# A change to a kernel

A Trainium2 kernel in raw Bass. Each change is traced through the code before it is run; then its result is given, and at the end why.

## The reference

~~~python
import math
import jax
import jax.numpy as jnp
from jax import lax
import numpy as np
D_MODEL = 1024
BATCH = 1
SEQ = 512
DEPTH = 1
HEAD_DIM = 64
N_HEADS_SB = 8
N_HEADS_DIL = 8
D_SB = N_HEADS_SB * HEAD_DIM
D_DIL = N_HEADS_DIL * HEAD_DIM
D_MIX = D_SB + D_DIL
D_FF = 2816
DIL_CONFIGS = ((128, 1), (512, 4), (2048, 16))
BLOCK = 128
N_BUCKETS = 32
MAX_DISTANCE = 2048
N_MOD = 9
EPS = 1e-6
NEG_INF = -1e30
kernel_name = 'hybrid_stickbreak_dilated_macaron_adaln'
def rmsnorm(x, g):
    x32 = x.astype(jnp.float32)
    y = x32 * lax.rsqrt(jnp.mean(x32 * x32, axis=-1, keepdims=True) + EPS)
    return y.astype(x.dtype) * g
def modulate(x, g, shift, scale):
    return rmsnorm(x, g) * (1 + scale[:, None, :]) + shift[:, None, :]
def swiglu(h, w_gate, w_up, w_down):
    return (jax.nn.silu(h @ w_gate) * (h @ w_up)) @ w_down
def to_heads(a, n_heads):
    b, s, _ = a.shape
    return a.reshape(b, s, n_heads, HEAD_DIM).transpose(0, 2, 1, 3)
def from_heads(a):
    b, h, s, d = a.shape
    return a.transpose(0, 2, 1, 3).reshape(b, s, h * d)
def t5_causal_bucket(n):
    max_exact = N_BUCKETS // 2
    nf = np.maximum(n, 1).astype(np.float32)
    large = max_exact + (np.log(nf / max_exact) / math.log(MAX_DISTANCE / max_exact)
                         * (N_BUCKETS - max_exact)).astype(np.int32)
    large = np.minimum(large, N_BUCKETS - 1)
    return np.where(n < max_exact, n, large).astype(np.int32)
def stick_breaking_attention(q, k, v):
    b, h, s, dh = q.shape
    n_blk = s // BLOCK
    scale = dh ** -0.5
    key_pos = jnp.arange(s)
    def one_block(blk):
        qb = lax.dynamic_slice_in_dim(q, blk * BLOCK, BLOCK, axis=2)
        z = jnp.einsum('bhtd,bhsd->bhts', qb, k).astype(jnp.float32) * scale
        q_pos = blk * BLOCK + jnp.arange(BLOCK)
        causal = key_pos[None, :] < q_pos[:, None]
        log_not = jnp.where(causal, jax.nn.log_sigmoid(-z), 0.0)
        suffix = lax.cumsum(log_not, axis=3, reverse=True) - log_not
        w = jnp.where(causal, jnp.exp(jax.nn.log_sigmoid(z) + suffix), 0.0)
        return jnp.einsum('bhts,bhsd->bhtd', w.astype(v.dtype), v)
    out = lax.map(one_block, jnp.arange(n_blk))
    return out.transpose(1, 2, 0, 3, 4).reshape(b, h, s, dh)
def dilated_config(q, k, v, bias_table, window, dilation):
    b, h, s, dh = q.shape
    n_steps = window // dilation
    sub_len = s // dilation
    n_blk = -(-sub_len // BLOCK)
    pad = n_blk * BLOCK - sub_len
    def to_residue(a):
        a = a.reshape(b, h, sub_len, dilation, dh).transpose(0, 1, 3, 2, 4)
        a = jnp.pad(a, ((0, 0), (0, 0), (0, 0), (0, pad), (0, 0)))
        return a.reshape(b, h, dilation, n_blk, BLOCK, dh)
    def with_prev(a):
        prev = jnp.pad(a, ((0, 0), (0, 0), (0, 0), (1, 0), (0, 0), (0, 0)))[:, :, :, :-1]
        return jnp.concatenate([prev, a], axis=4)
    qr = to_residue(q)
    kb = with_prev(to_residue(k))
    vb = with_prev(to_residue(v))
    z = jnp.einsum('bhrnqd,bhrnkd->bhrnqk', qr, kb).astype(jnp.float32) * (dh ** -0.5)
    step = BLOCK + np.arange(BLOCK)[:, None] - np.arange(2 * BLOCK)[None, :]
    in_band = (step >= 0) & (step <= n_steps)
    has_prev = (np.arange(n_blk)[:, None, None] > 0) | (np.arange(2 * BLOCK)[None, None, :] >= BLOCK)
    valid = in_band[None] & has_prev
    bias = bias_table[t5_causal_bucket(np.arange(n_steps + 1) * dilation)]
    bias = bias[np.clip(step, 0, n_steps)].astype(jnp.float32)
    z = z + bias.transpose(2, 0, 1)[None, :, None, None]
    z = jnp.where(valid[None, None, None], z, NEG_INF)
    m = jnp.max(z, axis=-1, keepdims=True)
    e = jnp.exp(z - m)
    denom = jnp.sum(e, axis=-1)
    o = jnp.einsum('bhrnqk,bhrnkd->bhrnqd', e.astype(v.dtype), vb) / denom[..., None].astype(v.dtype)
    lse = m[..., 0] + jnp.log(denom)
    def from_residue(a):
        a = a.reshape(b, h, dilation, n_blk * BLOCK, a.shape[-1])[:, :, :, :sub_len]
        return a.transpose(0, 1, 3, 2, 4).reshape(b, h, s, a.shape[-1])
    return from_residue(o), from_residue(lse[..., None])[..., 0]
def dilated_attention(q, k, v, bias_table):
    outs, lses = [], []
    for window, dilation in DIL_CONFIGS:
        o, lse = dilated_config(q, k, v, bias_table, window, dilation)
        outs.append(o)
        lses.append(lse)
    alpha = jax.nn.softmax(jnp.stack(lses, axis=0), axis=0)
    return jnp.einsum('cbhs,cbhsd->bhsd', alpha.astype(q.dtype), jnp.stack(outs, axis=0))
def token_mixer(h, w_in, g_sb_out, g_dil_out, w_out, rel_bias):
    qkv = h @ w_in
    q_sb, k_sb, v_sb, q_dil, k_dil, v_dil = jnp.split(
        qkv, [D_SB, 2 * D_SB, 3 * D_SB, 3 * D_SB + D_DIL, 3 * D_SB + 2 * D_DIL], axis=-1)
    o_sb = stick_breaking_attention(to_heads(q_sb, N_HEADS_SB), to_heads(k_sb, N_HEADS_SB),
                                    to_heads(v_sb, N_HEADS_SB))
    o_dil = dilated_attention(to_heads(q_dil, N_HEADS_DIL), to_heads(k_dil, N_HEADS_DIL),
                              to_heads(v_dil, N_HEADS_DIL), rel_bias)
    o_sb = rmsnorm(o_sb, g_sb_out[:, None, :])
    o_dil = rmsnorm(o_dil, g_dil_out[:, None, :])
    o = jnp.concatenate([from_heads(o_sb), from_heads(o_dil)], axis=-1)
    return o @ w_out
def setup_inputs(seed: int = 0) -> dict:
    key = jax.random.key(seed)
    ks = jax.random.split(key, 20)
    f32 = jnp.float32
    def nrm(k, shape, scale):
        return jax.random.normal(k, shape, f32) * scale
    def gain(k, shape):
        return 1.0 + 0.05 * jax.random.normal(k, shape, f32)
    L, D = DEPTH, D_MODEL
    return {
        'x': nrm(ks[0], (BATCH, SEQ, D), 1.0),
        'c': nrm(ks[1], (BATCH, D), 1.0),
        'w_ada': nrm(ks[2], (L, D, N_MOD * D), 0.5 * D ** -0.5),
        'b_ada': nrm(ks[3], (L, N_MOD * D), 0.02),
        'g_ffn1': gain(ks[4], (L, D)),
        'w1_gate': nrm(ks[5], (L, D, D_FF), D ** -0.5),
        'w1_up': nrm(ks[6], (L, D, D_FF), D ** -0.5),
        'w1_down': nrm(ks[7], (L, D_FF, D), D_FF ** -0.5),
        'g_mix': gain(ks[8], (L, D)),
        'w_in': nrm(ks[9], (L, D, 3 * D_MIX), D ** -0.5),
        'g_sb_out': gain(ks[10], (L, N_HEADS_SB, HEAD_DIM)),
        'g_dil_out': gain(ks[11], (L, N_HEADS_DIL, HEAD_DIM)),
        'w_out': nrm(ks[12], (L, D_MIX, D), D_MIX ** -0.5),
        'rel_bias': nrm(ks[13], (N_BUCKETS, N_HEADS_DIL), 0.5),
        'g_ffn2': gain(ks[14], (L, D)),
        'w2_gate': nrm(ks[15], (L, D, D_FF), D ** -0.5),
        'w2_up': nrm(ks[16], (L, D, D_FF), D ** -0.5),
        'w2_down': nrm(ks[17], (L, D_FF, D), D_FF ** -0.5),
        'g_final': gain(ks[18], (D,)),
    }
def reference(x, c, w_ada, b_ada, g_ffn1, w1_gate, w1_up, w1_down, g_mix, w_in, g_sb_out,
              g_dil_out, w_out, rel_bias, g_ffn2, w2_gate, w2_up, w2_down, g_final):
    for l in range(DEPTH):
        mod = (jax.nn.silu(c) @ w_ada[l] + b_ada[l]).reshape(c.shape[0], N_MOD, D_MODEL)
        sh1, sc1, gt1, sh2, sc2, gt2, sh3, sc3, gt3 = [mod[:, i] for i in range(N_MOD)]
        h = modulate(x, g_ffn1[l], sh1, sc1)
        x = x + 0.5 * gt1[:, None, :] * swiglu(h, w1_gate[l], w1_up[l], w1_down[l])
        h = modulate(x, g_mix[l], sh2, sc2)
        x = x + gt2[:, None, :] * token_mixer(h, w_in[l], g_sb_out[l], g_dil_out[l], w_out[l], rel_bias)
        h = modulate(x, g_ffn2[l], sh3, sc3)
        x = x + 0.5 * gt3[:, None, :] * swiglu(h, w2_gate[l], w2_up[l], w2_down[l])
    return rmsnorm(x, g_final)
_drawn_inputs = setup_inputs
def setup_inputs(seed=0):
    import zlib
    import numpy as np
    out = dict(_drawn_inputs(seed))
    spreads = {}
    factors = {'g_ffn1': 7.683, 'g_mix': 3.881, 'g_sb_out': 26.643, 'g_dil_out': 26.973, 'g_ffn2': 7.951}
    for name, (base, spread) in spreads.items():
        noise = np.random.default_rng([zlib.crc32(name.encode()), seed]).standard_normal(out[name].shape)
        drawn = base * np.exp(spread * noise) if base else spread * noise
        out[name] = jnp.asarray(drawn.astype(out[name].dtype))
    for name, factor in factors.items():
        out[name] = (out[name] * factor).astype(out[name].dtype)
    return out
~~~

## The kernel

This version passes the check below. Parts that the changes do not touch are left out, as marked.

~~~python
import numpy as np
import concourse.bass as bass
from concourse import mybir
from contextlib import ExitStack
SEQ, D, D_FF, DH = 512, 1024, 2816, 64
P = 128
KC = D // P
FC = D_FF // P
NB = SEQ // P
PAIRS = 8
N_SB = 4
D_GRP = 512
EPS = 1e-6
NEG = -1e30
PACK = sum(SEQ - P * j for j in range(NB))
ROW = 640
ADA_FIRST, ADA_COLS = 8, 256
ADA_BLOCKS = 9 * D // ADA_COLS
ARENA = 2 * FC * SEQ
SLOT = 2048
def build(nc, x, c, w_ada, b_ada, g_ffn1, w1_gate, w1_up, w1_down, g_mix, w_in, g_sb_out, g_dil_out, w_out,
          rel_bias, g_ffn2, w2_gate, w2_up, w2_down, g_final, masks, onehot, bias_rows, bias_copies, out):
    f32, f32r, i32 = mybir.dt.float32, mybir.dt.float32r, mybir.dt.int32
    ALU = mybir.AluOpType
    ACT = mybir.ActivationFunctionType
    ds = bass.ds
    ctx = ExitStack()
    with ctx:
        def sb(name, shape, dt=f32):
            return ctx.enter_context(nc.sbuf_tensor(name, shape, dt))
        def sem(name):
            return ctx.enter_context(nc.semaphore(name))
        xT = sb("xT", [P, KC * SEQ])
        hh = sb("hh", [P, KC, SEQ], f32r)
        hl = sb("hl", [P, KC, SEQ], f32r)
        w_raw = sb("w_raw", [P, 2 * SLOT])
        w_hi = sb("w_hi", [P, 2 * SLOT], f32r)
        w_lo = sb("w_lo", [P, 2 * SLOT], f32r)
        ada = sb("ada", [P, 8, ADA_COLS])
        ada_acc = sb("ada_acc", [P, 2, ADA_COLS])
        sumsq = sb("sumsq", [P, NB])
        tmp = sb("tmp", [P, 5, SEQ])
        ident = sb("ident", [P, P])
        ones = sb("ones", [P, P])
        vecs = sb("vecs", [P, 120])
# ... lines 46 to 49 left out
        eps = sb("eps", [P, 2])
# ... lines 51 to 55 left out
        at = [0]
        def place(name, shape, dt=f32):
            size = 4 * int(np.prod(shape[1:]))
            assert at[0] + size <= 4 * ARENA
            at[0] += size
            return nc.alloc_sbuf_tensor_at(name, shape, dt, offset=arena_at + at[0] - size)
# ... lines 62 to 68 left out
        at[0] = 0
        guh = place("guh", [P, FC * SEQ], f32r)
        gul = place("gul", [P, FC * SEQ], f32r)
        at[0] = 0
# ... lines 73 to 79 left out
        E = [place("E0", [P, PACK]), place("E1", [P, PACK])]
        mh = [place("mh0", [P, PACK], f32r), place("mh1", [P, PACK], f32r)]
        ml = [place("ml0", [P, PACK], f32r), place("ml1", [P, PACK], f32r)]
        maskm = place("maskm", [P, 5, P])
        maskr = place("maskr", [P, 4, P], f32r)
        halves = maskm[:, 4, :]
        at[0] = 0
        o_nat = place("o_nat", [P, NB, D])
        sil = [tmp[:, 0, :], tmp[:, 1, :]]
        gut = [tmp[:, 2, :], tmp[:, 3, :]]
        ssum = tmp[:, 4, :]
        adaf = ada[:, :, :].rearrange("p t n -> p (t n)")
        tbl = [adaf[:, SEQ * n:SEQ * n + SEQ] for n in range(2)]
        ident_r, ntri, nones, negm = (maskr[:, n, :] for n in range(4))
        ps = ctx.enter_context(nc.psum_tensor("ps", [P, 8, SEQ], f32))
        def bank(n):
            return ps[:, n, :]
        B_Y, B_MOD, B_ST = (4, 5), 6, 7
        B_MOD0 = (4, 5, 6)
        B_Z, B_O, B_P = (0, 3), 6, 7
        B_OUT = (7, 0, 1, 2, 4, 5, 3, 6)
        def two(ap, b0):
            return [(ap[:, 0:512], bank(b0)),
                    (ap[:, 512:1280].rearrange("p (b n) -> p b n", b=2), ps[:, b0 + 1:b0 + 3, 0:384])]
        OFF = [0, 512, 896, 1152]
        PB = [(0, 0), (1, 0), (2, 0), (2, 256)]
        WID = [SEQ - P * j for j in range(NB)]
# ... lines 107 to 122 left out
        s_sq, s_ssum, s_stat, s_ln, s_rstd = (sem(n) for n in ("s_sq", "s_ssum", "s_stat", "s_ln", "s_rstd"))
        s_t, s_hh, s_hl = (sem(n) for n in ("s_t", "s_hh", "s_hl"))
        s_gate, s_sil, s_up, s_gu, s_guh, s_gul = (sem(n) for n in ("s_gate", "s_sil", "s_up", "s_gu", "s_guh", "s_gul"))
        s_half, s_y, s_xn = sem("s_half"), sem("s_y"), sem("s_xn")
# ... lines 127 to 131 left out
        s_tbl = [sem("s_tbl0"), sem("s_tbl1")]
        s_zt, s_nm, s_ex, s_rd, s_pn = (sem(n) for n in ("s_zt", "s_nm", "s_ex", "s_rd", "s_pn"))
        s_osq, s_ost, s_oln, s_ors, s_ot, s_oh, s_ol = (
            sem(n) for n in ("s_osq", "s_ost", "s_oln", "s_ors", "s_ot", "s_oh", "s_ol"))
        s_copies, s_ident = sem("s_copies"), sem("s_ident")
        s_fy, s_ft, s_fo, s_out = sem("s_fy"), sem("s_ft"), sem("s_fo"), sem("s_out")
        N_FFN1, N_DOWN1, N_OUT, N_FFN2, N_DOWN2 = 0, 11, 19, 21, 32
        GB, DB = FC // 2, KC
        ADA_LOOP = ADA_BLOCKS - ADA_FIRST
        ADA_DOWN = ADA_LOOP - 2 * GB
        H0 = 2 * N_SB
        Y_OUT, Y_FFN2 = KC, 2 * KC
        def X(ch):
            return xT[:, SEQ * ch:SEQ * ch + SEQ]
        def part(t, n):
            return t[:, OFF[n]:OFF[n] + WID[n]]
        block = ctx.enter_context(nc.Block())
        @block.sync
        def _(sp):
            wv = w_ada[0].rearrange("(t p) n -> p t n", p=P)
            def load_first(b):
                for m in range(2):
                    sp.dma_start(ada0[b][:, :, m, :], wv[:, :, m * D + P * b:m * D + P * b + P]).then_inc(s_ada0[b], 16)
            def load_ada(n):
                for e, free in enumerate((s_adah, s_adap)):
                    sp.wait_ge(free, n + 1)
                    sp.dma_start(ada[:, 4 * e:4 * e + 4, :], wv[:, 4 * e:4 * e + 4, ds((n + ADA_FIRST) * ADA_COLS, ADA_COLS)]
                                 ).then_inc(s_adal[e], 16)
            def load(name, n, src):
                s = slots[name]
                sp.wait_ge(s["split"], n + 1)
                t, cols = src.shape[1], src.shape[2]
                dst = s["raw"][:, 0:t * cols].rearrange("p (t n) -> p t n", t=t)
                sp.dma_start(dst, src).then_inc(s["loaded"], 16)
            def load_ffn(f, wg, wu, wd, n0, n1):
                g = wg[0].rearrange("(t p) n -> p t n", p=P)
                u = wu[0].rearrange("(t p) n -> p t n", p=P)
                d = wd[0].rearrange("(t p) n -> p t n", p=P)
                if f == 0:
                    sp.wait_ge(s_masks, 16)
                    sp.dma_start(x_nat[:], x[0].rearrange("(b p) d -> p b d", p=P)).then_inc(s_x, 16)
                    load_first(0)
                    load("A", n0, g[:, :, 0:256])
                    load_first(1)
                    load("B", n0, u[:, :, 0:256])
                    for b in range(2, ADA_FIRST):
                        load_first(b)
                    sp.wait_ge(s_browc, 2)
                    sp.dma_start(bias_rows, brow[0:8, :]).then_inc(s_browd, 16)
                    load_ada(0)
                    load_ada(1)
                with sp.Fori(1 - f, GB) as i:
                    load("A", n0 + i, g[:, :, ds(i * 256, 256)])
                    if f == 0:
                        load_ada(2 * i)
                    load("B", n0 + i, u[:, :, ds(i * 256, 256)])
                    if f == 0:
                        load_ada(2 * i + 1)
                with sp.Fori(0, ADA_DOWN) as m:
                    load("A", n1 + m, d[:, 0:11, ds(m * P, P)])
                    load("B", n1 + m, d[:, 11:22, ds(m * P, P)])
                    if f == 0:
                        load_ada(m + 2 * GB)
                for m in range(ADA_DOWN, DB):
                    load("A", n1 + m, d[:, 0:11, m * P:m * P + P])
                    load("B", n1 + m, d[:, 11:22, m * P:m * P + P])
# ... lines 198 to 206 left out
            def load_table(h):
                src = bass.AP(tensor=bias_copies.tensor, offset=(h - H0) * P * ROW + P - 1, ap=[[ROW - 1, P], [1, SEQ]])
                sp.dma_start(tbl[h % 2], src).then_inc(s_tbl[h % 2], 16)
            sp.wait_ge(s_copies, 16)
            sp.wait_ge(s_adap, ADA_LOOP + 1)
            load_table(H0)
            load_table(H0 + 1)
            for p in range(N_SB, PAIRS):
# ... lines 215 to 217 left out
                if p > N_SB:
                    for h in (2 * p, 2 * p + 1):
                        sp.wait_ge(s_nm, h - H0 - 1)
                        load_table(h)
            for name in "qkv":
                sp.wait_ge(slots[name]["split"], PAIRS + 1)
            wo = w_out[0].rearrange("(t p) n -> p t n", p=P)
            with sp.Fori(0, 2) as i:
                load("A", N_OUT + i, wo[:, :, ds(i * 512, 256)])
                load("B", N_OUT + i, wo[:, :, ds(i * 512 + 256, 256)])
            load_ffn(1, w2_gate, w2_up, w2_down, N_FFN2, N_DOWN2)
            ov = out[0].rearrange("(b p) d -> p b d", p=P)
            for n in range(4):
                sp.wait_ge(s_fo, 2 * n + 2)
                sp.dma_start(ov[:, :, 256 * n:256 * n + 256], o_nat[:, :, 256 * n:256 * n + 256]).then_inc(s_out, 16)
            sp.wait_ge(s_out, 64)
        ADA_POOL, ADA_DVE = (0, 1, 3, 5), (2, 4, 6, 7)
        @block.gpsimd
        def _(pool):
            pool.sem_inc(s_adah, 1)
            pool.sem_inc(s_adap, 1)
            nc.gpsimd.memset(rel[:], 1.0).then_inc(s_rel1, 1)
            nc.gpsimd.memset(ones[:], 1.0).then_inc(s_ones, 1)
            nc.gpsimd.memset(eps[:, 0:1], EPS).then_inc(s_eps, 1)
            nc.gpsimd.memset(eps[:, 1:2], 1.0).then_inc(s_eps, 1)
            tt = nc.gpsimd.tensor_tensor
            def times_c(a, t, n):
                return tt(a, a, csil[:, t:t + n].unsqueeze(2).broadcast_to([P, n, ADA_COLS]), ALU.mult)
            pool.wait_ge(s_csil, 1)
            for n, b in enumerate(ADA_POOL):
                pool.wait_ge(s_ada0[b], 32)
                a = ada0[b][:, :, :, :].rearrange("p t m n -> p t (m n)")
                times_c(a, 0, KC).then_inc(s_adax, 1)
                pool.wait_ge(s_adax, 2 * n + 1)
                tt(a[:, 0:4, :], a[:, 0:4, :], a[:, 4:8, :], ALU.add).then_inc(s_adax, 1)
                pool.wait_ge(s_adax, 2 * n + 2)
                tt(a[:, 0:2, :], a[:, 0:2, :], a[:, 2:4, :], ALU.add).then_inc(s_sump, 1)
            with pool.Fori(0, ADA_LOOP // 2) as i:
                for r in range(2):
                    n = 2 * i + r
                    acc = ada_acc[:, r, :]
                    for e in range(2):
                        a = ada[:, 4 * e:4 * e + 4, :]
                        pool.wait_ge(s_adal[e], 16 * n + 16)
                        times_c(a, 4 * e, 4).then_inc(s_adac, 1)
                        pool.wait_ge(s_adac, 5 * n + 2 * e + 1)
                        tt(a[:, 0:2, :], a[:, 0:2, :], a[:, 2:4, :], ALU.add).then_inc(s_adac, 1)
                        pool.wait_ge(s_adac, 5 * n + 2 * e + 2)
                        if e == 0:
                            pool.wait_ge(s_adam, n + 1)
                            tt(acc, a[:, 0, :], a[:, 1, :], ALU.add).then_inc(s_adah, 1)
                    tt(a[:, 0, :], a[:, 0, :], a[:, 1, :], ALU.add).then_inc(s_adac, 1)
                    pool.wait_ge(s_adac, 5 * n + 5)
                    pool.wait_ge(s_adah, n + 2)
                    tt(acc, acc, a[:, 0, :], ALU.add).then_inc(s_adap, 1)
            def lo(name, p):
                s = slots[name]
                pool.wait_ge(s["his"], p + 1)
                tt(s["lo"], s["raw"], s["hi"].bitcast(f32), ALU.subtract).then_inc(s["split"], 1)
            for name in "qkv":
                lo(name, 0)
            pool.wait_ge(s_stat, 1)
            nc.gpsimd.memset(vph[:].bitcast(f32), 0.0).then_inc(s_vz, 1)
            nc.gpsimd.memset(vpl[:].bitcast(f32), 0.0).then_inc(s_vz, 1)
            with pool.Fori(1, PAIRS) as p:
                for name in "qkv":
                    lo(name, p)
            lo("B", N_FFN2)
        @block.scalar
        def _(act):
            fn = nc.scalar.activation
            def hi(name, n):
                s = slots[name]
                act.wait_ge(s["loaded"], 16 * n + 16)
                fn(s["hi"], s["raw"], ACT.Copy).then_inc(s["his"], 1)
            parts = [(b_ada[0].rearrange("(r n) -> r n", n=P), 0, 72), (c[0].rearrange("(r n) -> r n", n=P), 72, 8),
                     (g_ffn1[0].rearrange("(r n) -> r n", n=P), 80, 8), (g_mix[0].rearrange("(r n) -> r n", n=P), 88, 8),
# ... lines 295 to 297 left out
            for src, o, n in parts:
                act.dma_start(rows[o:o + n, :], src).then_inc(s_vec, 16)
            act.dma_start(maskf[:], masks[0]).then_inc(s_masks, 16)
            act.dma_start(oneh[0:33, :], onehot).then_inc(s_oneh, 16)
            act.wait_ge(s_rel1, 1)
            act.dma_start(rel[0:32, :], rel_bias).then_inc(s_oneh, 16)
            act.sem_inc(s_sil, 2)
            act.sem_inc(s_oln, 1)
            act.wait_ge(s_masks, 16)
            fn(ident[:], maskf[:], ACT.Copy).then_inc(s_ident, 1)
            act.wait_ge(s_eps, 2)
            act.wait_ge(s_vecs, 1)
            fn(csil[:], vecs[:, 72:80], ACT.Silu).then_inc(s_csil, 1)
            def rstd(k):
                if k == 0:
                    act.wait_ge(s_bcast, NB)
                else:
                    act.wait_ge(s_stat, k)
                fn(ssum, bank(B_ST), ACT.Ln, bias=eps[:, 0:1], scale=1.0 / D).then_inc(s_ln, 1)
                act.wait_ge(s_ln, k + 1)
                fn(ssum, ssum, ACT.Exp, scale=-0.5).then_inc(s_rstd, 1)
            act.wait_ge(s_x, 16)
            for b in range(NB):
# ... lines 321 to 323 left out
                fn(tmp[:, e:e + 2, :].rearrange("p a n -> p (a n)"), x_nat[:, b, :], ACT.Square,
                   accum_out=sumsq[:, b:b + 1]).then_inc(s_sumsq, 1)
            nc.scalar.preload_act_table_set("natural_log_exp_and_others")
            rstd(0)
            for ch in range(0, KC, 2):
                act.wait_ge(s_xt, ch + 1)
                fn(X(ch), bank(0), ACT.Copy).then_inc(s_xev[0], 1)
            def ada_product(n):
                b = ADA_DVE[n]
                act.wait_ge(s_ada0[b], 32)
                for t in range(KC):
                    last = fn(ada0[b][:, t, :, :], ada0[b][:, t, :, :], ACT.Copy, scale=csil[:, t:t + 1])
                last.then_inc(s_adav, 1)
            def modulated(k):
                if k > 0:
                    rstd(k)
                for ch in range(KC):
                    act.wait_ge(s_t, KC * k + ch + 1)
                    fn(hh[:, ch, :], tmp[:, ch % 4, :], ACT.Identity, bias=mod[:, 24 * k + ch:24 * k + ch + 1]).then_inc(s_hh, 1)
                    if k == 0 and ch == 0:
                        hi("B", N_FFN1)
                    if k == 0 and ch in (0, 1, 3, 4):
                        ada_product((ch + 1) // 2 if ch < 4 else 3)
            def square(k, ch, buf):
                act.wait_ge(s_xn, KC * (k - 1) + ch + 3)
                act.wait_ge(s_ssum, KC * (k - 1) + ch + 1)
                fn(gut[buf], xT[:, ds(ch * SEQ, SEQ)], ACT.Square).then_inc(s_sq, 1)
            def ffn(f, n0, n1):
                if f > 0:
                    hi("B", n0)
                modulated(2 * f)
                nc.scalar.preload_act_table_set("silu_and_others")
                with act.Fori(0, GB) as i:
                    j0 = 2 * i + FC * f
                    for r in range(2):
                        act.wait_ge(s_gate, j0 + r + 1)
                        if r == 1:
                            hi("A", n0 + i + 1)
                        act.wait_ge(s_gu, j0 + r + 1)
                        fn(sil[r], bank(r), ACT.Silu).then_inc(s_sil, 1)
                    for r in range(2):
                        act.wait_ge(s_gu, j0 + r + 3)
                        fn(guh[:, ds(i * 1024 + SEQ * r, SEQ)], gut[r], ACT.Copy).then_inc(s_guh, 1)
                    hi("B", n0 + i + 1)
                def down(m, r, last):
                    act.wait_ge(s_half, KC * f + m + 1)
                    if not last:
                        hi("A", n1 + m + 1)
                    else:
                        if f == 0:
                            hi("q", 0)
                            hi("k", 0)
                        nc.scalar.preload_act_table_set("natural_log_exp_and_others")
                    square(2 * f + 1, m, r)
                    if not last:
                        hi("B", n1 + m + 1)
                with act.Fori(0, 3) as i:
                    for r in range(2):
                        down(2 * i + r, r, False)
                down(6, 0, False)
                down(7, 1, True)
            hi("A", N_FFN1)
            ffn(0, N_FFN1, N_DOWN1)
            def evac_q(p):
                act.wait_ge(s_pq, p + 1)
                fn(qh[:], bank(B_P), ACT.Copy, scale=DH ** -0.5).then_inc(s_qh, 1)
            def evac_k(p):
                act.wait_ge(s_pk, p + 1)
                fn(kh[:], bank(B_O), ACT.Copy).then_inc(s_kh, 1)
            def evac_v(p, b=B_P):
                act.wait_ge(s_pv, p + 1)
                fn(vsb[:], bank(b), ACT.Copy).then_inc(s_vsb, 1)
            def evac_values(p):
                act.wait_ge(s_vt, p + 1)
                fn(vph[:, :, 0:3:2, :], by_token, ACT.Copy).then_inc(s_vh, 1)
            def stick_softplus(h, r):
                act.wait_ge(s_abs, h + 1)
                fn(E[r][:], E[r][:], ACT.Exp, scale=-1.0).then_inc(s_e, 1)
                act.wait_ge(s_e, h + 1)
                fn(E[r][:], E[r][:], ACT.Ln, bias=eps[:, 1:2]).then_inc(s_l, 1)
            def softplus_hi(h, r):
                act.wait_ge(s_sp, h + 1)
                fn(mh[r][:], E[r][:], ACT.Copy).then_inc(s_sph, 1)
# ... lines 407 to 413 left out
            def dil_exp(h, r):
                act.wait_ge(s_nm, h - H0 + 1)
                for n in range(NB):
                    last = fn(part(E[r], n), part(E[r], n), ACT.Exp, bias=stats[:, r, 1, n:n + 1],
                              accum_out=stats[:, r, 2, n:n + 1])
                last.then_inc(s_ex, 1)
            def dil_weights(h, r):
                act.wait_ge(s_tr, h + 1)
                for o, z in two(mh[r], B_Z[r]):
                    last = fn(o, z, ACT.Copy)
                last.then_inc(s_wh, 1)
            def out_square(p):
                act.wait_ge(s_avh, 2 * p + 2)
                fn(gut[0], bank(B_O), ACT.Square).then_inc(s_osq, 1)
            def out_rstd(p, b=B_P):
                act.wait_ge(s_ost, p + 1)
                fn(sil[1], bank(b), ACT.Ln, bias=eps[:, 0:1], scale=1.0 / DH).then_inc(s_oln, 1)
                act.wait_ge(s_oln, p + 2)
                fn(sil[1], sil[1], ACT.Exp, scale=-0.5).then_inc(s_ors, 1)
            def out_hi(p):
                act.wait_ge(s_ot, p + 2)
                fn(oTh[:, ds(p * SEQ, SEQ)], sil[0], ACT.Copy).then_inc(s_oh, 1)
# ... lines 436 to 491 left out
            for ch in range(KC):
                if ch in (1, 3, 5):
                    act.wait_ge(s_y, Y_OUT + ch + 1)
                    hi("ABA"[ch // 2], (N_OUT + 1, N_OUT + 1, N_FFN2)[ch // 2])
                square(2, ch, ch % 2)
            ffn(1, N_FFN2, N_DOWN2)
            rstd(3)
            for ch in range(KC):
                act.wait_ge(s_ft, ch + 1)
                fn(o_nat[:, :, P * ch:P * ch + P], bank(ch % 2).rearrange("p (b n) -> p b n", b=NB),
                   ACT.Copy).then_inc(s_fo, 1)
        @block.vector
        def _(dve):
            tt, stt = nc.vector.tensor_tensor, nc.vector.scalar_tensor_tensor
            def lo(name, n):
                s = slots[name]
                dve.wait_ge(s["his"], n + 1)
                tt(s["lo"], s["raw"], s["hi"].bitcast(f32), ALU.subtract).then_inc(s["split"], 1)
# ... lines 510 to 516 left out
            dve.wait_ge(s_vect, 1)
            nc.vector.tensor_copy(vecs[:], ps[:, 4, 0:120]).then_inc(s_vecs, 1)
            for b in range(NB):
                dve.wait_ge(s_sumsq, b + 1)
# ... lines 521 to 529 left out
            def add_squares(k, ch, buf):
                dve.wait_ge(s_sq, KC * (k - 1) + ch + 1)
                dve.wait_ge(s_ssum, KC * (k - 1) + ch + 1)
                tt(ssum, ssum, gut[buf], ALU.add).then_inc(s_ssum, 1)
            def ada_first(n):
                dve.wait_ge(s_adav, n + 1)
                a = ada0[ADA_DVE[n]][:, :, :, :].rearrange("p t m n -> p t (m n)")
                tt(a[:, 0:4, :], a[:, 0:4, :], a[:, 4:8, :], ALU.add).then_inc(s_sumv, 1)
                dve.wait_ge(s_sumv, 2 * n + 1)
                tt(a[:, 0:2, :], a[:, 0:2, :], a[:, 2:4, :], ALU.add).then_inc(s_sumv, 1)
            def mod_first(ch):
                dve.wait_ge(s_mod0, ch + 1)
                tt(mod[:, ch:ch + KC + 1:KC], ps[:, B_MOD0[ch % 3], 0:2], vecs[:, ch:ch + KC + 1:KC], ALU.add).then_inc(s_modv0, 1)
                dve.wait_ge(s_modv0, ch + 1)
                stt(amp[:, ch:ch + 1], mod[:, KC + ch:KC + ch + 1], 1.0, vecs[:, 80 + ch:81 + ch], ALU.add, ALU.mult).then_inc(s_amp0, 1)
                dve.wait_ge(s_amp0, ch + 1)
            def ada_vec(n, col):
                dve.wait_ge(s_adam, n + 3)
                o = 2 * ADA_FIRST + 2 * n
                tt(mod[:, ds(o, 2)], ps[:, B_MOD, col:col + 2], vecs[:, ds(o, 2)], ALU.add).then_inc(s_modv, 1)
            def amplitude(k, count):
                stt(amp[:, KC * k:KC * k + KC], mod[:, 24 * k + 8:24 * k + 16], 1.0, vecs[:, 80 + 8 * k:88 + 8 * k],
                    ALU.add, ALU.mult).then_inc(s_amp, 1)
                dve.wait_ge(s_amp, count)
            def gate_of(k, factor, count):
                nc.vector.tensor_scalar(hgate[:, KC * k:KC * k + KC], mod[:, 24 * k + 16:24 * k + 24], factor, None,
                                        ALU.mult).then_inc(s_amp, 1)
                dve.wait_ge(s_amp, count)
            def modulated(k):
                dve.wait_ge(s_rstd, k + 1)
                def h_lo(ch):
                    dve.wait_ge(s_hh, KC * k + ch + 1)
                    stt(hl[:, ch, :], tmp[:, ch % 4, :], mod[:, 24 * k + ch:24 * k + ch + 1], hh[:, ch, :].bitcast(f32),
                        ALU.add, ALU.subtract).then_inc(s_hl, 1)
# ... lines 564 to 585 left out
            def residual(y, ch, b, buf, k, g, last):
                dve.wait_ge(s_y, y + 1)
                xs = xT[:, ds(ch * SEQ, SEQ)]
                stt(xs, bank(b), hgate[:, ds(ch + KC * g, 1)], xs, ALU.mult, ALU.add).then_inc(s_xn, 1)
                if not last:
                    add_squares(k, ch, buf)
            def ffn(f, n0, n1):
                modulated(2 * f)
                dve.wait_ge(s_browd, 16)
                with dve.Fori(0, GB) as i:
                    j0 = 2 * i + FC * f
                    if f == 0:
                        ada_vec(2 * i, 0)
                    lo("A", n0 + i + 1)
                    for r in range(2):
                        dve.wait_ge(s_sil, j0 + r + 3)
                        dve.wait_ge(s_up, j0 + r + 1)
                        tt(gut[r], sil[r], bank(2 + r), ALU.mult).then_inc(s_gu, 1)
                        dve.wait_ge(s_guh, j0 + r + 1)
                        o = i * 1024 + SEQ * r
                        tt(gul[:, ds(o, SEQ)], gut[r], guh[:, ds(o, SEQ)].bitcast(f32), ALU.subtract).then_inc(s_gul, 1)
                    lo("B", n0 + i + 1)
                    if f == 0:
                        ada_vec(2 * i + 1, 2)
                if f == 0:
                    dve.wait_ge(s_modv, 2 * GB + 1)
                    gate_of(0, 0.5, 1)
                def down(m, r, last):
                    if not last:
                        lo("A", n1 + m + 1)
                    residual(Y_FFN2 * f + m, m, B_Y[r], r, 2 * f + 1, 2 * f, last)
                    if not last:
                        lo("B", n1 + m + 1)
                with dve.Fori(0, 3) as i:
                    for r in range(2):
                        down(2 * i + r, r, False)
                        if f == 0:
                            ada_vec(2 * i + r + 2 * GB, 4 * r)
                down(6, 0, False)
                down(7, 1, True)
            ffn(0, N_FFN1, N_DOWN1)
            def q_lo(p):
                dve.wait_ge(s_qh, p + 1)
                stt(ql[:], bank(B_P), DH ** -0.5, qh[:].bitcast(f32), ALU.mult, ALU.subtract).then_inc(s_qr, 1)
            def k_lo(p):
                dve.wait_ge(s_kh, p + 1)
                tt(kl[:], bank(B_O), kh[:].bitcast(f32), ALU.subtract).then_inc(s_kr, 1)
            def v_lo(p):
                dve.wait_ge(s_vh, p + 1)
                tt(vpl[:, :, 0:3:2, :], by_token, vph[:, :, 0:3:2, :].bitcast(f32), ALU.subtract).then_inc(s_vr, 1)
            def stick_abs(h, r):
                dve.wait_ge(s_s, h + 1)
                for e, z in two(E[r], B_Z[r]):
                    last = nc.vector.tensor_scalar(e.bitcast(i32), z.bitcast(i32), 0x7FFFFFFF, None, ALU.bitwise_and)
                last.then_inc(s_abs, 1)
            def stick_softplus(h, r):
                dve.wait_ge(s_l, h + 1)
                for e, z in two(E[r], B_Z[r]):
                    last = stt(e, z, 0.0, e, ALU.max, ALU.add)
                last.then_inc(s_sp, 1)
            def softplus_lo(h, r):
                dve.wait_ge(s_sph, h + 1)
                tt(ml[r][:], E[r][:], mh[r][:].bitcast(f32), ALU.subtract).then_inc(s_spl, 1)
            def stick_lo(h, r):
                dve.wait_ge(s_wh, h + 1)
                tt(ml[r][:], E[r][:], mh[r][:].bitcast(f32), ALU.subtract).then_inc(s_wlo, 1)
# ... lines 652 to 670 left out
            def dil_lo(h, r):
                dve.wait_ge(s_wh, h + 1)
                for (l, z), (w, _) in zip(two(ml[r], B_Z[r]), two(mh[r], B_Z[r])):
                    last = tt(l, z, w.bitcast(f32), ALU.subtract)
                last.then_inc(s_wlo, 1)
            def out_norm(p):
                dve.wait_ge(s_ors, p + 1)
                stt(sil[0], bank(B_O), vecs[:, ds(p + 112, 1)], sil[1], ALU.mult, ALU.mult).then_inc(s_ot, 1)
            def out_lo(p):
                dve.wait_ge(s_oh, p + 1)
                o = ds(p * SEQ, SEQ)
                tt(oTl[:, o], sil[0], oTh[:, o].bitcast(f32), ALU.subtract).then_inc(s_ol, 1)
# ... lines 683 to 725 left out
            out_lo(PAIRS - 1)
            for ch in range(KC):
                residual(Y_OUT + ch, ch, B_OUT[ch], ch % 2, 2, 1, ch == KC - 1)
                if ch in (0, 2, 4):
                    lo("ABA"[ch // 2], (N_OUT + 1, N_OUT + 1, N_FFN2)[ch // 2])
            ffn(1, N_FFN2, N_DOWN2)
            dve.wait_ge(s_rstd, 4)
            for ch in range(KC):
                if ch >= 2:
                    dve.wait_ge(s_ft, ch - 1)
                stt(sil[ch % 2], X(ch), vecs[:, 104 + ch:105 + ch], ssum, ALU.mult, ALU.mult).then_inc(s_fy, 1)
        @block.tensor
        def _(pe):
            mm = nc.tensor.matmul
            def product(dst, w_h, w_l, a_h, a_l, start, stop):
                mm(dst, w_h, a_h, start=start, stop=False, skip_group_check=True)
                mm(dst, w_h, a_l, start=False, stop=False, skip_group_check=True)
                return mm(dst, w_l, a_h, start=False, stop=stop, skip_group_check=True)
            def tile(name, t, cols, col):
                s = slots[name]
                o = t * cols + col
                return s["hi"][:, o:o + P], s["lo"][:, o:o + P]
            pe.sem_inc(s_adam, 2)
            pe.wait_ge(s_vec, 128)
            pe.wait_ge(s_ident, 1)
            nc.tensor.transpose(ps[:, 4, 0:120], rows[0:120, :], ident[0:120, 0:120]).then_inc(s_vect, 1)
            pe.wait_ge(s_ones, 1)
            for b in range(NB):
                pe.wait_ge(s_diag, b + 1)
                mm(ps[:, B_ST, P * b:P * b + P], ones[:], diag[:, b % 2, :], start=True, stop=True).then_inc(s_bcast, 1)
            pe.wait_ge(s_x, 16)
            for ch in range(KC):
# ... lines 758 to 763 left out
            mm(ps[0:8, 2, :], rel[0:33, 0:8], oneh[0:33, 0:512], start=True, stop=True)
            mm(ps[0:8, 3, 0:128], rel[0:33, 0:8], oneh[0:33, 512:640], start=True, stop=True).then_inc(s_brow, 1)
            def stat(k):
                pe.wait_ge(s_ssum, KC * k)
                mm(bank(B_ST), ones[:], ssum, start=True, stop=False, skip_group_check=True)
                pe.wait_ge(s_sq, KC * k)
                mm(bank(B_ST), ones[:], gut[1], start=False, stop=True, skip_group_check=True).then_inc(s_stat, 1)
            def modulation_first(ch):
                if ch in ADA_POOL:
# ... lines 773 to 782 left out
            def ada_block(n, r, col):
                pe.wait_ge(s_adap, n + 2)
                pe.wait_ge(s_modv, n + 1)
                for e in range(2):
                    last = mm(ps[:, B_MOD, col + e:col + e + 1], ada_acc[:, r, P * e:P * e + P], ones[:, 0:1],
                              start=True, stop=True)
                last.then_inc(s_adam, 1)
            def ffn(f, n0, n1):
                early = range(4 - 2 * f)
                def first_product(b, k):
                    w_h, w_l = tile("AB"[b // 2], k, 256, P * (b % 2))
                    last = product(bank(b), w_h, w_l, hh[:, k, :], hl[:, k, :], k == 0, k == KC - 1)
                    if k == KC - 1:
                        last.then_inc(s_gate if b < 2 else s_up, 1)
                if f == 0:
                    modulation_first(0)
# ... lines 799 to 832 left out
                def down(m, r):
                    pe.wait_ge(s_xn, m + Y_FFN2 * f + 1)
                    for n, name in enumerate("AB"):
                        pe.wait_ge(slots[name]["split"], n1 + m + 2)
                        pe.wait_ge(s_gul, FC * f + 11 * n + 11)
                        for k in range(11):
                            w_h, w_l = tile(name, k, P, 0)
                            o = SEQ * (11 * n + k)
                            last = product(bank(B_Y[r]), w_h, w_l, guh[:, o:o + SEQ], gul[:, o:o + SEQ],
                                           n == 0 and k == 0, n == 1 and k == 10)
                        if n == 0:
                            last.then_inc(s_half, 1)
                    last.then_inc(s_y, 1)
                with pe.Fori(0, ADA_DOWN // 2) as i:
                    for r in range(2):
                        down(2 * i + r, r)
                        if f == 0:
                            ada_block(2 * i + r + 2 * GB, r, 4 * r)
                down(6, 0)
                down(7, 1)
                stat(2 * f + 1)
            ffn(0, N_FFN1, N_DOWN1)
            def project(name, p, b, free, count, done):
                pe.wait_ge(slots[name]["split"], p + 2)
                pe.wait_ge(free, count)
                for k in range(KC):
                    w_h, w_l = tile(name, k, P, 0)
                    last = product(bank(b), w_h, w_l, hh[:, k, :], hl[:, k, :], k == 0, k == KC - 1)
                last.then_inc(done, 1)
            def values_by_token(p):
                pe.wait_ge(s_vsb, p + 1)
                for b in range(NB):
                    last = nc.tensor.transpose(ps[:, B_P, P * b:P * b + P], vsb[:, P * b:P * b + P], ident[:])
                last.then_inc(s_vt, 1)
# ... lines 867 to 910 left out
            def scores(p, r, dil):
                pe.wait_ge(s_qr, p + 1)
                pe.wait_ge(s_kr, p + 1)
                pe.wait_ge(s_wlo, 2 * p + r + 1)
                (dil_scores if dil else stick_scores)(2 * p + r, r)
            def out_stat(p, b=B_P):
                pe.wait_ge(s_osq, p + 1)
                mm(bank(b), halves, gut[0], start=True, stop=True).then_inc(s_ost, 1)
# ... lines 919 to 954 left out
            def out_part(ch, pairs):
                name = "AABB"[ch % 4]
                pe.wait_ge(slots[name]["split"], N_OUT + ch // 4 + 2)
                for k in pairs:
                    pe.wait_ge(s_ol, k + 1)
                    w_h, w_l = tile(name, k, 256, P * (ch % 2))
                    o = SEQ * k
                    last = product(bank(B_OUT[ch]), w_h, w_l, oTh[:, o:o + SEQ], oTl[:, o:o + SEQ], k == 0, k == PAIRS - 1)
                if k == PAIRS - 1:
                    last.then_inc(s_y, 1)
# ... lines 965 to 983 left out
                out_part(ch, range(7, 8))
            out_part(3, range(2, 8))
            for ch in range(4, KC):
                out_part(ch, range(8))
            stat(2)
            ffn(1, N_FFN2, N_DOWN2)
            for ch in range(KC):
                pe.wait_ge(s_fy, ch + 1)
                if ch >= 2:
                    pe.wait_ge(s_fo, ch - 1)
                for b in range(NB):
                    last = nc.tensor.transpose(ps[:, ch % 2, P * b:P * b + P], sil[ch % 2][:, P * b:P * b + P], ident[:])
                last.then_inc(s_ft, 1)
_INS = ["x", "c", "w_ada", "b_ada", "g_ffn1", "w1_gate", "w1_up", "w1_down", "g_mix", "w_in", "g_sb_out", "g_dil_out",
        "w_out", "rel_bias", "g_ffn2", "w2_gate", "w2_up", "w2_down", "g_final"]
def _shape_constants():
    import math
    k, q = np.arange(P)[:, None], np.arange(P)[None, :]
    masks = np.stack([
        (k == q).astype(np.float32),
        -(k >= q).astype(np.float32),
        -np.ones((P, P), np.float32),
        np.where(k < q, 0, NEG).astype(np.float32),
        (k // DH == q // DH).astype(np.float32),
    ])
    n = SEQ - 1 - np.arange(ROW)
    near = np.maximum(n, 0)
    large = 16 + (np.log(np.maximum(near, 1).astype(np.float32) / 16) / math.log(2048 / 16) * 16).astype(np.int32)
    bucket = np.where(near < 16, near, np.minimum(large, 31))
    times = (n <= 128).astype(int) + (n % 4 == 0) + (n % 16 == 0)
    times = np.where(n >= 0, times, 0)
    onehot = np.zeros((33, ROW), np.float32)
    onehot[bucket, np.arange(ROW)] = 1
    onehot[32] = np.where(times > 0, np.log(np.maximum(times, 1)), NEG)
    return masks, onehot
def kernel(**inputs):
# ... lines 1020 to 1026 left out
    for name, a in feeds:
        arrays[f"in_{name}"] = a
        args.append(nc.dram_tensor(f"in_{name}", a.shape, f32, kind="ExternalInput").ap())
    args.append(nc.dram_tensor("bias_rows", (8, ROW), f32, kind="Internal").ap())
    args.append(nc.dram_tensor("bias_copies", (8, P, ROW), f32, kind="Internal").ap())
    args.append(nc.dram_tensor("out_0", (1, SEQ, D), f32, kind="ExternalOutput").ap())
# ... lines 1033 to 1036 left out
~~~

## The check

Each version is built for the chip and then run in the instruction-level simulator with its race detector on. The run must end, and the outputs must be finite and agree with the reference within bounds. A version can fail by a data race, a semaphore race, a deadlock, NaN or inf, wrong values, a read of memory that it has not written, or a refusal by the build. The simulator fills memory that was never written with NaN and refuses most reads of bytes that still belong to an earlier tile. The race detector takes semaphore waits and drains, with what follows from them, as order. Queue order serves between TensorE's matmuls and transposes, except in the row-tile case below; on another engine it does not order a compute instruction's write after an earlier compute instruction's read, whatever the distance. It also counts as data races, when nothing orders them, two engines on one PSUM bank and 32-partition quadrant, reads included; two matmuls from different row tiles of one tiling mode into one bank and quadrant; and two Pool instructions in which different Q7 cores both read or both write the same 16 partitions, the cores being counted from each operand's start partition. A wait on an engine's compute instruction covers its earlier compute instructions. Most reads of SBUF or PSUM bytes last written under another tensor's name are refused, padding included.

## Change 1, to the kernel above

~~~diff
--- before.py
+++ after.py
@@ -31,8 +31,11 @@
         def sem(name):
             return ctx.enter_context(nc.semaphore(name))
         xT = sb("xT", [P, KC * SEQ])
-        hh = sb("hh", [P, KC, SEQ], f32r)
-        hl = sb("hl", [P, KC, SEQ], f32r)
+        input_at = (nc.sbuf_base + 31) // 32 * 32
+        sb("input_region", [P, 2 * KC * SEQ + 8])
+        hh = nc.alloc_sbuf_tensor_at("hh", [P, KC, SEQ], f32r, offset=input_at)
+        hl = nc.alloc_sbuf_tensor_at("hl", [P, KC, SEQ], f32r, offset=input_at + 4 * KC * SEQ)
+        o_nat = nc.alloc_sbuf_tensor_at("o_nat", [P, NB, D], f32, offset=input_at)
         w_raw = sb("w_raw", [P, 2 * SLOT])
         w_hi = sb("w_hi", [P, 2 * SLOT], f32r)
         w_lo = sb("w_lo", [P, 2 * SLOT], f32r)
@@ -83,8 +86,6 @@
         maskm = place("maskm", [P, 5, P])
         maskr = place("maskr", [P, 4, P], f32r)
         halves = maskm[:, 4, :]
-        at[0] = 0
-        o_nat = place("o_nat", [P, NB, D])
         sil = [tmp[:, 0, :], tmp[:, 1, :]]
         gut = [tmp[:, 2, :], tmp[:, 3, :]]
         ssum = tmp[:, 4, :]
@@ -135,6 +136,7 @@
             sem(n) for n in ("s_osq", "s_ost", "s_oln", "s_ors", "s_ot", "s_oh", "s_ol"))
         s_copies, s_ident = sem("s_copies"), sem("s_ident")
         s_fy, s_ft, s_fo, s_out = sem("s_fy"), sem("s_ft"), sem("s_fo"), sem("s_out")
+        s_fl, s_fr, s_fs = sem("s_fl"), sem("s_fr"), [sem("s_fs0"), sem("s_fs1")]
         N_FFN1, N_DOWN1, N_OUT, N_FFN2, N_DOWN2 = 0, 11, 19, 21, 32
         GB, DB = FC // 2, KC
         ADA_LOOP = ADA_BLOCKS - ADA_FIRST
@@ -227,9 +229,11 @@
                 load("B", N_OUT + i, wo[:, :, ds(i * 512 + 256, 256)])
             load_ffn(1, w2_gate, w2_up, w2_down, N_FFN2, N_DOWN2)
             ov = out[0].rearrange("(b p) d -> p b d", p=P)
-            for n in range(4):
-                sp.wait_ge(s_fo, 2 * n + 2)
-                sp.dma_start(ov[:, :, 256 * n:256 * n + 256], o_nat[:, :, 256 * n:256 * n + 256]).then_inc(s_out, 16)
+            for n in range(2):
+                for e in range(2):
+                    b = 2 * e + n
+                    sp.wait_ge(s_fs[e], n + 1)
+                    sp.dma_start(ov[:, b, :], o_nat[:, b, :]).then_inc(s_out, 16)
             sp.wait_ge(s_out, 64)
         ADA_POOL, ADA_DVE = (0, 1, 3, 5), (2, 4, 6, 7)
         @block.gpsimd
@@ -302,6 +306,7 @@
             act.wait_ge(s_rel1, 1)
             act.dma_start(rel[0:32, :], rel_bias).then_inc(s_oneh, 16)
             act.sem_inc(s_sil, 2)
+            act.sem_inc(s_fo, 2)
             act.sem_inc(s_oln, 1)
             act.wait_ge(s_masks, 16)
             fn(ident[:], maskf[:], ACT.Copy).then_inc(s_ident, 1)
@@ -348,6 +353,9 @@
                 act.wait_ge(s_xn, KC * (k - 1) + ch + 3)
                 act.wait_ge(s_ssum, KC * (k - 1) + ch + 1)
                 fn(gut[buf], xT[:, ds(ch * SEQ, SEQ)], ACT.Square).then_inc(s_sq, 1)
+            def by_token_out(ch, b):
+                act.wait_ge(s_ft, ch + 3)
+                fn(o_nat[:, :, ds(P * ch, P)], bank(b).rearrange("p (b n) -> p b n", b=NB), ACT.Copy).then_inc(s_fo, 1)
             def ffn(f, n0, n1):
                 if f > 0:
                     hi("B", n0)
@@ -374,13 +382,15 @@
                             hi("q", 0)
                             hi("k", 0)
                         nc.scalar.preload_act_table_set("natural_log_exp_and_others")
+                    if f == 1 and (m != 0 if isinstance(m, int) else True):
+                        by_token_out(m - 1, 1 - r)
                     square(2 * f + 1, m, r)
                     if not last:
                         hi("B", n1 + m + 1)
+                down(0, 0, False)
                 with act.Fori(0, 3) as i:
                     for r in range(2):
-                        down(2 * i + r, r, False)
-                down(6, 0, False)
+                        down(2 * i + 1 + r, 1 - r, False)
                 down(7, 1, True)
             hi("A", N_FFN1)
             ffn(0, N_FFN1, N_DOWN1)
@@ -495,11 +505,15 @@
                     hi("ABA"[ch // 2], (N_OUT + 1, N_OUT + 1, N_FFN2)[ch // 2])
                 square(2, ch, ch % 2)
             ffn(1, N_FFN2, N_DOWN2)
-            rstd(3)
-            for ch in range(KC):
-                act.wait_ge(s_ft, ch + 1)
-                fn(o_nat[:, :, P * ch:P * ch + P], bank(ch % 2).rearrange("p (b n) -> p b n", b=NB),
-                   ACT.Copy).then_inc(s_fo, 1)
+            act.wait_ge(s_stat, 3)
+            fn(sumsq[:], ps[:, B_ST, 0:NB], ACT.Ln, bias=eps[:, 0:1], scale=1.0 / D).then_inc(s_fl, 1)
+            act.wait_ge(s_fl, 1)
+            fn(sumsq[:], sumsq[:], ACT.Exp, scale=-0.5).then_inc(s_fr, 1)
+            act.wait_ge(s_fr, 1)
+            by_token_out(KC - 1, 1)
+            act.wait_ge(s_fo, KC + 2)
+            for b in range(2):
+                fn(o_nat[:, b, :], o_nat[:, b, :], ACT.Copy, scale=sumsq[:, b:b + 1]).then_inc(s_fs[0], 1)
         @block.vector
         def _(dve):
             tt, stt = nc.vector.tensor_tensor, nc.vector.scalar_tensor_tensor
@@ -614,14 +628,19 @@
                     if not last:
                         lo("A", n1 + m + 1)
                     residual(Y_FFN2 * f + m, m, B_Y[r], r, 2 * f + 1, 2 * f, last)
+                    if f == 1:
+                        dve.wait_ge(s_xn, Y_FFN2 + m + 3)
+                        dve.wait_ge(s_ft, m + 1)
+                        nc.vector.tensor_scalar(sil[r], xT[:, ds(m * SEQ, SEQ)], vecs[:, ds(m + 104, 1)], None,
+                                                ALU.mult).then_inc(s_fy, 1)
                     if not last:
                         lo("B", n1 + m + 1)
-                with dve.Fori(0, 3) as i:
+                down(0, 0, False)
+                with dve.Fori(0, ADA_DOWN // 2) as i:
                     for r in range(2):
-                        down(2 * i + r, r, False)
+                        down(2 * i + 1 + r, 1 - r, False)
                         if f == 0:
                             ada_vec(2 * i + r + 2 * GB, 4 * r)
-                down(6, 0, False)
                 down(7, 1, True)
             ffn(0, N_FFN1, N_DOWN1)
             def q_lo(p):
@@ -729,11 +748,10 @@
                 if ch in (0, 2, 4):
                     lo("ABA"[ch // 2], (N_OUT + 1, N_OUT + 1, N_FFN2)[ch // 2])
             ffn(1, N_FFN2, N_DOWN2)
-            dve.wait_ge(s_rstd, 4)
-            for ch in range(KC):
-                if ch >= 2:
-                    dve.wait_ge(s_ft, ch - 1)
-                stt(sil[ch % 2], X(ch), vecs[:, 104 + ch:105 + ch], ssum, ALU.mult, ALU.mult).then_inc(s_fy, 1)
+            dve.wait_ge(s_fr, 1)
+            dve.wait_ge(s_fo, KC + 2)
+            for b in range(2, NB):
+                nc.vector.tensor_scalar(o_nat[:, b, :], o_nat[:, b, :], sumsq[:, b:b + 1], None, ALU.mult).then_inc(s_fs[1], 1)
         @block.tensor
         def _(pe):
             mm = nc.tensor.matmul
@@ -745,6 +763,7 @@
                 s = slots[name]
                 o = t * cols + col
                 return s["hi"][:, o:o + P], s["lo"][:, o:o + P]
+            pe.sem_inc(s_ft, 2)
             pe.sem_inc(s_adam, 2)
             pe.wait_ge(s_vec, 128)
             pe.wait_ge(s_ident, 1)
@@ -787,6 +806,12 @@
                     last = mm(ps[:, B_MOD, col + e:col + e + 1], ada_acc[:, r, P * e:P * e + P], ones[:, 0:1],
                               start=True, stop=True)
                 last.then_inc(s_adam, 1)
+            def by_token_out(ch, r):
+                pe.wait_ge(s_fy, ch + 1)
+                pe.wait_ge(s_fo, ch + 1)
+                for b in range(NB):
+                    last = nc.tensor.transpose(ps[:, r, P * b:P * b + P], sil[r][:, P * b:P * b + P], ident[:])
+                last.then_inc(s_ft, 1)
             def ffn(f, n0, n1):
                 early = range(4 - 2 * f)
                 def first_product(b, k):
@@ -842,16 +867,18 @@
                                            n == 0 and k == 0, n == 1 and k == 10)
                         if n == 0:
                             last.then_inc(s_half, 1)
+                            if f == 1 and (m != 0 if isinstance(m, int) else True):
+                                by_token_out(m - 1, 1 - r)
                     last.then_inc(s_y, 1)
+                down(0, 0)
                 with pe.Fori(0, ADA_DOWN // 2) as i:
                     for r in range(2):
-                        down(2 * i + r, r)
+                        down(2 * i + 1 + r, 1 - r)
                         if f == 0:
                             ada_block(2 * i + r + 2 * GB, r, 4 * r)
-                down(6, 0)
                 down(7, 1)
-                stat(2 * f + 1)
             ffn(0, N_FFN1, N_DOWN1)
+            stat(1)
             def project(name, p, b, free, count, done):
                 pe.wait_ge(slots[name]["split"], p + 2)
                 pe.wait_ge(free, count)
@@ -987,13 +1014,16 @@
                 out_part(ch, range(8))
             stat(2)
             ffn(1, N_FFN2, N_DOWN2)
-            for ch in range(KC):
-                pe.wait_ge(s_fy, ch + 1)
-                if ch >= 2:
-                    pe.wait_ge(s_fo, ch - 1)
+            for src in (ssum, gut[1]):
+                if src is ssum:
+                    pe.wait_ge(s_ssum, 3 * KC)
+                else:
+                    pe.wait_ge(s_sq, 3 * KC)
                 for b in range(NB):
-                    last = nc.tensor.transpose(ps[:, ch % 2, P * b:P * b + P], sil[ch % 2][:, P * b:P * b + P], ident[:])
-                last.then_inc(s_ft, 1)
+                    last = mm(ps[:, B_ST, b:b + 1], src[:, P * b:P * b + P], ones[:, 0:1],
+                              start=src is ssum and b == 0, stop=src is not ssum, skip_group_check=True)
+            last.then_inc(s_stat, 1)
+            by_token_out(KC - 1, 1)
 _INS = ["x", "c", "w_ada", "b_ada", "g_ffn1", "w1_gate", "w1_up", "w1_down", "g_mix", "w_in", "g_sb_out", "g_dil_out",
         "w_out", "rel_bias", "g_ffn2", "w2_gate", "w2_up", "w2_down", "g_final"]
 def _shape_constants():
~~~

### Trace

1. Inventory, in diff order.
   - `hh` and `hl` move into `input_region` at `input_at`. `o_nat` leaves the arena for the same offset.
   - New semaphores are `s_fl`, `s_fr` and `s_fs[0..1]`.
   - The SP output DMA goes by token block `b`, gated by `s_fs`.
   - ACT starts `s_fo` at 2. It gains `by_token_out`, `down(0)` is peeled, the loop runs `2*i+1+r` with buffer `1-r`, and a new tail uses `sumsq`.
   - DVE writes `sil[r]` inside `down` for f=1, has a shifted loop with `ada_vec`, and scales blocks 2 and 3 at the end.
   - PE starts `s_ft` at 2, transposes into banks 0 and 1 inside `down`, shifts its loop, moves `stat(1)`, and computes the last statistic as columns of bank 7.
   - Left out wholly or in part: ffn's up/gate body, modulated, and the arena and start-count lines.

2. Where does `o_nat` lie, and who used those bytes? Its size is 4·1024·4 = 16384 bytes. `hh` is 8·512·4 = 16384 bytes, so `o_nat` covers exactly `hh`, and `hl` begins at `input_at + 16384`. The region has 32 spare bytes, and rounding costs at most 31. Printed tensors sum to 90112 (arena) + 16384 + 32768 + 49152 + 8192 + 2048 + 16 + 10240 + 1024 + 480 = 210416 bytes, plus `eps`. The rest is left out, so no full total can be formed; growth is under 64 bytes. The four new semaphores are few against the 256 on the core, of which some are reserved.

3. Can `o_nat` be written while `hh` is still read? The first write is ACT `by_token_out(0, 0)` after `act.wait_ge(s_ft, 3)`. `s_ft` starts at 2, so 3 means the PE transposes for ch 0 finished, inside PE `down(1)`. The Trainium skill's TensorE page says matmuls complete in program order, so all ffn products reading `hh` are finished. DVE's read of `hh` in `h_lo` increments `s_hl`, which feeds those products. No later write to `hh` exists after ffn(1). Ordered.

4. Names. Final readers take `o_nat[:, b, :]`, all 1024 columns. ACT writes `ds(P*ch, P)` for ch 0..6 in `down(1..7)` and ch 7 in the tail, so every byte is written as `o_nat`. Both scalers wait `s_fo >= KC + 2` = 10, which is 2 + 8 evacuations.

5. Buffer parity in the shifted loops. i=0: r=0 gives m=1, buffer 1; r=1 gives m=2, buffer 0. i=1: m=3, buffer 1 and m=4, buffer 0. i=2: m=5, buffer 1 and m=6, buffer 0. The peeled m=0 uses 0, and `down(7, 1)` uses 1. PE, ACT and DVE agree, and `by_token_out(m - 1, 1 - r)` pairs an even channel with buffer 0.

6. Does `sil[r]` get overwritten too early? DVE waits `s_ft >= m + 1`. At m=2 that is 3, so transposes of ch 0 are done; at m=7 it is 8, so ch 5 is done. For m=0 and 1 the previous users are ACT's Silu and DVE's own product into `gut`. DVE then waited `s_guh`, which ACT raises after `act.wait_ge(s_gu, j0 + r + 3)`, so the product had completed. A DVE write after its own earlier read is thus covered by a semaphore chain.

7. Does the DVE read of xT see the residual? `s_xn` must start at 2, as `square` requires `KC*(k-1)+ch+3`. Residual m of ffn(1) brings it to 2+16+m+1 = m+19; the new wait is `Y_FFN2 + m + 3` = m+19. It is exact.

8. PSUM banks 0 and 1. PE's transpose of ch waits `s_fo >= ch + 1`. ch=0 and 1 pass on the initial 2; ch=2 needs 3, ACT's evacuation of ch 0; ch=7 needs 8, evacuation of ch 5. Are the first two safe against ACT's last Silu reads? PE `down(0)` at n=1 waits `s_gul >= 22+22` = 44, and each gul follows gu and Silu. By PE order the transposes come later. The accumulation interrupted in bank 4 or 5 is elsewhere, so no bits of it are cleared.

9. A cycle in ffn(1)? Take m=4.
   - PE finishes the first half and raises `s_half`, then needs `s_fy >= 4` from DVE `down(3)`.
   - That instruction follows residual 3 (`s_y`), `add_squares(3)` and `s_ft >= 4` (ch 1 transposed in PE `down(2)`).
   - Square 3 on ACT follows evacuation of ch 2, transposed in PE `down(3)`.
   - PE also needs `s_fo >= 4`, evacuation of ch 1 in ACT `down(2)`.
   - Lo and hi of A and B for m=4 belong to the engines' `down(3)`.
   
   Every need points backwards. At m=7, ACT evacuates ch 6 after PE's ch 6 transpose (`s_ft >= 9`), then squares ch 7. PE's last ch 7 transpose needs `s_fy >= 8`, after residual 7. No circle.

10. The ada blocks in ffn(0) now follow `down(1..6)`. `ADA_DOWN` = 36−8−22 = 6.
   - PE block 22 needs `s_adap >= 24`, Pool's block 22, which needs `s_adam >= 23` (block 20).
   - SP `load_ada(25)` at m=3 needs Pool 24, which needs block 22, now after PE `down(1)`; SP already loaded slices up to 3.
   - At the end, `load_ada(27)` needs Pool 26 and so PE block 24, after `down(3)`. Block 27 itself follows `down(6)` and needs Pool 27, which needs block 25.
   - PE block n waits `s_modv >= n+1`, DVE's vector n−1, issued after the matching DVE `down`.
   
   Columns 4·r and `ada_acc` r keep n's parity. Closed by these counts.

11. Last statistic. `s_ssum` reaches 24 and `s_sq` 24, as the old `stat(3)` required. Eight matmuls write columns 0..3 of bank 7: only ssum with b=0 has start true. The skill's PSUM page says that clears the whole bank's bits on the written quadrants and not data, so columns 1..3 overwrite on their first write. The gut[1] pass then finds all four bits set and adds. Each column is the sum over partitions for tokens 128b+p. Are M and N legal? M=128, N=1, fp32, the shape `ada_block` uses.

12. Tail. `s_stat`: `stat(1)` gives 1, `stat(2)` gives 2, this gives 3, which ACT awaits before reading bank 7. Ln, wait `s_fl`, Exp, wait `s_fr`. `sumsq` was last used in the start-up norm, long since ordered. ACT's Copy with a `[P,1]` scale and DVE's `tensor_scalar` act exactly in place; the skill's 2-port hazard concerns partial overlap, whereas here source and destination coincide. `sumsq[:, b]` matches `o_nat[:, b, :]`, with the gain applied before the transpose. The result is x·g·rstd.

13. Stores. SP waits `s_fs[0]` 1, `s_fs[1]` 1, `s_fs[0]` 2, `s_fs[1]` 2 for b = 0, 2, 1, 3. ACT raises the first for 0 then 1, DVE the second for 2 then 3. Each semaphore has one incrementing engine, and four DMAs give 64. `s_fo` and `s_ft` are also raised by one engine each, start value included.

14. Forecast. No fault follows from the printed lines. The riskiest new access is the `o_nat` write over `hh` during ffn(1), closed by `act.wait_ge(s_ft, ch + 3)` and TensorE completion order. Residual risk sits in the left-out allocations and start counts. A pass is expected.

Verdict before the run: it passes the check (chance of passing: 88 in 100).

### Result

The version passed the check.

## Why change 1 passed

A near version gave wrong values:

~~~text
output 0 (1, 512, 1024): relative error 1.646e+00 (under 2e-2 is asked for); farthest at (0, 299, 225): -21.84785270690918 for -6.1770124435424805
~~~

From that version to this one:

~~~diff
--- before.py
+++ after.py
@@ -1021,6 +1021,6 @@
                     pe.wait_ge(s_sq, 3 * KC)
                 for b in range(NB):
-                    last = mm(ps[:, B_ST, b:b + 1], src[:, P * b:P * b + P], ones[:, 0:1], start=src is ssum,
-                              stop=src is not ssum, skip_group_check=True)
+                    last = mm(ps[:, B_ST, b:b + 1], src[:, P * b:P * b + P], ones[:, 0:1],
+                              start=src is ssum and b == 0, stop=src is not ssum, skip_group_check=True)
             last.then_inc(s_stat, 1)
             by_token_out(KC - 1, 1)
~~~

The final statistic could break most easily. Eight matmuls write columns 0 to 3 of bank 7, first from `ssum`, then from `gut[1]`. The skill's PSUM page gives the rule: a matmul with start set clears the written-bits of the whole 2 KiB bank on the quadrants it writes, and not the data. A later matmul without start overwrites where the bit is clear and adds where it is set.

`start=src is ssum and b == 0` starts only the first matmul. Columns 1 to 3 find clear bits and overwrite, and the `gut[1]` pass then adds in all four columns.

The near version had `start=src is ssum`, so each of b = 1, 2, 3 cleared the bits of the columns before it. After b = 3 only column 3 was marked. The `gut[1]` pass then replaced columns 0, 1 and 2 with the squares of channel chunk 7 alone. `scale=1.0 / D` still divides by 1024, so the factor in `sumsq` comes out too large.

The message fits. Its farthest element is token 299, in block 2 (tokens 256 to 383), one of the damaged columns. Its value is about 3.54 times the expected one with the sign kept, as a too large scale would give. The relative error of 1.646 likewise suits three damaged blocks of four.

The trace in hindsight. Step 11 decided it: "only ssum with b=0 has start true", so "columns 1..3 overwrite on their first write" and the `gut[1]` pass adds. That is exactly what the near version lacks. Step 14 named the `o_nat` write over `hh` as riskiest, closed by `act.wait_ge(s_ft, ch + 3)`; the near run shows the start flag was a real risk too, and step 11 had closed it.

Step 7 inferred the start count of `s_xn` from `square`, step 10 used that of `s_modv`, step 12 took the early use of `sumsq` as ordered, and step 2 could form no full space total. These rested on left-out lines. The pass settles them for the build and the simulator; a run on a chip is not run.

To carry over. When one full-width accumulation is split into several column groups that are open together in one PSUM bank and the same quadrants, check that only the first matmul issued there has start set, and follow each column's written-bit up to the pass that must add.
